# A change to a kernel

A Trainium2 kernel in Tile for eight cores. Each change is traced through the code before it is run; then its result is given, and at the end why.

## The inputs

From the reference program:

~~~python
D_MODEL = 1024
BATCH = 1
SEQ = 256
DEPTH = 2
HEAD_DIM = 64
A_HEADS = 6
A_KV_HEADS = 2
A_GROUP = A_HEADS // A_KV_HEADS
A_WIDTH = A_HEADS * HEAD_DIM
A_KV_DIM = A_KV_HEADS * HEAD_DIM
WINDOW = 128
BLOCK = 128
SSM_WIDTH = D_MODEL // 4
SSM_GROUP_CH = 16
SSM_GROUPS = SSM_WIDTH // SSM_GROUP_CH
SSM_STATE = 64
DT_MIN = 1e-3
DT_MAX = 1e-1
MLA_HEADS = 6
MLA_NOPE = 64
MLA_ROPE = 32
MLA_V = 64
MLA_Q_RANK = 192
MLA_KV_RANK = 128
MLA_WIDTH = MLA_HEADS * MLA_V
ROPE_BASE = 10000.0
MIX_WIDTH = A_WIDTH + SSM_WIDTH + MLA_WIDTH
IN_SIZES = [A_WIDTH, A_KV_DIM, A_KV_DIM, SSM_WIDTH, MLA_Q_RANK, MLA_KV_RANK, MLA_ROPE]
IN_COLS = sum(IN_SIZES)
N_EXPERT_GROUPS = 4
EXPERTS_PER_GROUP = 8
TOP_K = 2
D_EXPERT = D_MODEL // 4
EPS = 1e-6
NEG_INF = -1e30
kernel_name = "hymba_style_hybrid_encoder"
~~~

The reference program's inputs, by name, type and shape, before any split over the cores:

~~~text
x: bfloat16 [1, 256, 1024]
ln1_g: bfloat16 [2, 1024]
w_in: bfloat16 [2, 1024, 1248]
attn_sink: bfloat16 [2, 6]
ssm_lam_re: bfloat16 [2, 2, 16, 64]
ssm_lam_im: bfloat16 [2, 2, 16, 64]
ssm_log_dt: bfloat16 [2, 2, 16]
ssm_b_re: bfloat16 [2, 2, 16, 64, 16]
ssm_b_im: bfloat16 [2, 2, 16, 64, 16]
ssm_c_re: bfloat16 [2, 2, 16, 16, 64]
ssm_c_im: bfloat16 [2, 2, 16, 16, 64]
ssm_d: bfloat16 [2, 256]
ssm_w_glu: bfloat16 [2, 256, 512]
ssm_b_glu: bfloat16 [2, 512]
mla_q_norm_g: bfloat16 [2, 192]
mla_w_uq: bfloat16 [2, 192, 576]
mla_kv_norm_g: bfloat16 [2, 128]
mla_w_ukv: bfloat16 [2, 128, 768]
out_g_attn: bfloat16 [2, 384]
out_g_ssm: bfloat16 [2, 256]
out_g_mla: bfloat16 [2, 384]
w_out: bfloat16 [2, 1024, 1024]
ln2_g: bfloat16 [2, 1024]
w_router_group: bfloat16 [2, 1024, 4]
b_router_group: bfloat16 [2, 4]
w_router_expert: bfloat16 [2, 1024, 32]
b_router_expert: bfloat16 [2, 32]
w_gate: bfloat16 [2, 4, 8, 1024, 256]
w_up: bfloat16 [2, 4, 8, 1024, 256]
w_down: bfloat16 [2, 4, 8, 256, 1024]
final_g: bfloat16 [1024]
~~~

## The kernel

This version passes the check below. Parts that the changes do not touch are left out, as marked.

~~~python
import math
import concourse.bass as bass
import concourse.tile as tile
from concourse import mybir
ALL = [list(range(8))]
R8 = ("core_a", "core_b", "hbm")
BF = mybir.dt.bfloat16
F32 = mybir.dt.float32
FH = mybir.dt.float16
ALU = mybir.AluOpType
ACT = mybir.ActivationFunctionType
AX = mybir.AxisListType.X
EPS = 1e-6
RND = 12582912.0
# ... lines 15 to 34 left out
def bc(ap, axis, n):
    a = ap.unsqueeze(axis)
    s = list(a.shape)
    s[axis] = n
    return a.broadcast_to(s)
def kernel(tc: tile.TileContext, ins: dict, outs: list) -> None:
    nc = tc.nc
    V, S, G, T, D = nc.vector, nc.scalar, nc.gpsimd, nc.tensor, nc.sync
# ... lines 43 to 53 left out
    with tc.sbuf_pool(name="cst", bufs=1) as cp, \
# ... lines 55 to 83 left out
        W = []
        for l in range(2):
            w = {}
            w["src"] = ins["w_in"][l].rearrange("(k p) n -> p k n", p=128)
            W.append(w)
        def load_win(l, gate=None):
            w = W[l]
# ... lines 91 to 93 left out
            if gate is not None:
                G.tensor_copy(win[0:1, 0, 0:768:32], gate.broadcast_to([1, 24]))
# ... lines 96 to 115 left out
        dume = cp.tile([1, 2], F32, name="dume")
        G.memset(dume[:], 0.0)
        with tc.issue_after(iln.ins):
            S.activation(out=dume[:, 1:2], in_=dume[:, 0:1], func=ACT.Exp)
# ... lines 120 to 130 left out
        def load_wglu(l):
            w = W[l]
# ... lines 133 to 136 left out
        def load_exp(l, e, gate=None, part=3):
            w = W[l]
# ... lines 139 to 142 left out
            if gate is not None:
                G.tensor_copy(wg[0:1, 0, 0:1], gate)
# ... lines 145 to 150 left out
        def load_small(l):
            w = W[l]
# ... lines 153 to 156 left out
        def load_out(l):
            w = W[l]
# ... lines 159 to 182 left out
        wu01, wd01 = load_exp(0, 1, part=1)
        ident = cp.tile([128, 128], BF, name="ident")
        G.memset(ident[:], 1.0)
        G.affine_select(out=ident[:], in_=ident[:], pattern=[[1, 128]], compare_op=ALU.is_equal,
                        fill=0.0, base=0, channel_multiplier=-1)
# ... lines 188 to 213 left out
        V.tensor_copy(gl1[32:36, :].rearrange("r (g p) -> r g p", g=2), bc(ldt[32:36, :], 2, 64))
# ... lines 215 to 217 left out
        V.tensor_scalar(out=rang[64:96, 1, :], in0=ps_r[64:96, :], scalar1=0.25, scalar2=None, op0=ALU.add)
        V.tensor_scalar(out=rrnd[64:96], in0=rang[64:96], scalar1=RND, scalar2=-RND, op0=ALU.add, op1=ALU.add)
        irs = V.tensor_tensor(out=rang[64:96], in0=rang[64:96], in1=rrnd[64:96], op=ALU.subtract)
# ... lines 221 to 225 left out
        nv = cp.tile([128, 2, 69], F32, name="nv")
        G.iota(nv[:, 0, 0:5], pattern=[[1, 5]], base=0, channel_multiplier=0, allow_small_or_imprecise_dtypes=True)
        G.iota(nv[:, 1, 0:5], pattern=[[-1, 5]], base=4, channel_multiplier=0, allow_small_or_imprecise_dtypes=True)
        for d in range(2):
            G.iota(nv[:, d, 5:69], pattern=[[4, 64]], base=0, channel_multiplier=0,
# ... lines 231 to 261 left out
        S.activation(out=nsq[:], in_=xin[:, 0, :], func=ACT.Square, scale=1.0 / 32, accum_out=ms0[:, 0:1])
        nsq2 = tp.tile([128, 1024], BF, name="nsq2", tag="osq")
        S.activation(out=nsq2[:], in_=xin[:, 1, :], func=ACT.Square, scale=1.0 / 32, accum_out=ms0[:, 1:2])
# ... lines 265 to 274 left out
        G.tensor_scalar(out=mse[:], in0=ms0[:], scalar1=EPS, scalar2=None, op0=ALU.add)
# ... lines 276 to 282 left out
        sm = cp.tile([128, 16, 4], F32, name="sm")
        dtv, lrd, vcy, den, nr, fr, fi, t0, t1 = (sm[:, i, :] for i in range(9))
        def ld(ap):
            return ap.rearrange("p (l d) n -> p l d n", l=2)
        S.activation(out=dtv, in_=gt1[:, 32:36], func=ACT.Exp)
        V.tensor_tensor(out=lrd, in0=lre, in1=dtv, op=ALU.mult)
        V.scalar_tensor_tensor(out=vcy, in0=lim, scalar=1.0 / (2 * math.pi), in1=dtv, op0=ALU.mult, op1=ALU.mult)
        mg = cp.tile([128, 4, 5], F32, name="mg")
        V.tensor_tensor(out=ld(mg[:]), in0=ld(bc(lrd, 2, 5)), in1=bc(nv[:, :, 0:5], 1, 2), op=ALU.mult)
        img = S.activation(out=mg[:], in_=mg[:], func=ACT.Exp)
        sc5 = cp.tile([128, 2, 4, 5], F32, name="sc5")
# ... lines 294 to 305 stand in the diff
            V.tensor_scalar(out=xg[:, k, :], in0=px[0][:, k, :], scalar1=gt1[:, k:k + 1], scalar2=None, op0=ALU.mult)
            ixa = S.activation(out=xg[:, 4 + k, :], in_=px[1][:, k, :], func=ACT.Copy, scale=gt1[:, 4 + k:5 + k])
        with tc.issue_after(img.ins), tc.issue_after(ixa.ins):
            S.activation(out=rope[64:96], in_=rang[64:96], func=ACT.Sin, scale=6.283185)
            is5 = S.activation(out=sc5[:], in_=ang5[:], func=ACT.Sin, scale=6.283185)
        selw = tp.tile([128, 384], F32, name="selw", tag="kr")
        G.memset(selw[:], 1.0)
        G.affine_select(out=selw[:], in_=selw[:], pattern=[[1, 384]], compare_op=ALU.is_equal,
                        fill=0.0, base=-128, channel_multiplier=-1)
        sel = cp.tile([128, 2, 64], F32, name="sel")
        for t in range(2):
# ... lines 317 to 319 left out
        V.tensor_scalar(out=selh[:], in0=sel[:], scalar1=0.125, scalar2=None, op0=ALU.mult)
        selE = cp.tile([128, 2, 64], F32, name="selE")
        V.tensor_scalar(out=selE[:], in0=sel[:], scalar1=EPS, scalar2=None, op0=ALU.mult)
        idE = cp.tile([128, 128], F32, name="idE")
        G.tensor_scalar(out=idE[:], in0=ident[:], scalar1=EPS, scalar2=None, op0=ALU.mult)
        ropeq = cp.tile([96, 2, 64], F32, name="ropeq")
        V.tensor_copy(ropeq[:], rope[:, :, bass.ds(qb64, 64)])
# ... lines 327 to 332 left out
        RSI = {}
# ... lines 334 to 340 left out
        def rs_rows(mse, rsh, prs):
            rsb = tp.tile([128, 256], F32, name="rsb")
            irb = V.tensor_copy(rsb[:], prs[:])
            RSI["rsb"] = irb
# ... lines 345 to 357 left out
        def sumsq_cols(sq, after):
# ... lines 359 to 364 left out
            V.tensor_scalar(out=mse[:], in0=pcol[:], scalar1=EPS, scalar2=None, op0=ALU.add)
# ... lines 366 to 372 left out
        def project(win, xg, sq):
# ... lines 374 to 399 left out
            RSI["pj"] = m_
# ... lines 401 to 416 left out
        def mixer_ckv(l, pC, mse):
# ... lines 418 to 425 left out
            if l == 0:
                with tc.issue_after(ifi.ins):
                    V.scalar_tensor_tensor(out=mk[:], in0=mse[:], scalar=EPS, in1=pck[:], op0=ALU.mult, op1=ALU.add)
# ... lines 429 to 433 left out
        def rk_spread(rkh):
            prk = ps("b", (128, 256))
            for t in range(2):
                RSI["prk"] = T.matmul(prk[:, 128 * t:128 * t + 128], lhsT=rkh[:, t:t + 1].broadcast_to([128, 128]), rhs=identh[:],
# ... lines 438 to 443 left out
        rotk(W[0])
        PR = project(W[0]["win"], xg, None)
# ... lines 446 to 463 left out
        pQ0, xq0 = project_q(W[0]["win"], xg)
        project_qa(W[0]["win"], pQ0, xq0)
        PR = PR + (pQ0,)
        m4t = []
        for l in range(2):
            m4 = cp.tile([128, 2, 2, 64], F32, name=f"m4{l}")
            for d in range(2):
                G.tensor_copy(m4[:, d], bc(mg[:, 2 * l + d, 4:5] if d == 0 else mg[:, 2 * l + d, 0:1], 1, 2).broadcast_to([128, 2, 64]))
# ... lines 472 to 474 left out
        V.tensor_tensor(out=an[:, 0], in0=mg[:], in1=sc5[:, 1], op=ALU.mult)
        V.tensor_tensor(out=an[:, 1], in0=mg[:], in1=sc5[:, 0], op=ALU.mult)
# ... lines 477 to 480 left out
        V.tensor_scalar(out=nr, in0=a1r, scalar1=-1.0, scalar2=None, op0=ALU.add)
        V.tensor_tensor(out=den, in0=lre, in1=lre, op=ALU.mult)
        V.tensor_tensor(out=t0, in0=lim, in1=lim, op=ALU.mult)
        V.tensor_tensor(out=den, in0=den, in1=t0, op=ALU.add)
        V.reciprocal(out=den, in_=den)
        V.tensor_tensor(out=fr, in0=nr, in1=lre, op=ALU.mult)
        V.tensor_tensor(out=t0, in0=a1i, in1=lim, op=ALU.mult)
        V.tensor_tensor(out=fr, in0=fr, in1=t0, op=ALU.add)
        V.tensor_tensor(out=fr, in0=fr, in1=den, op=ALU.mult)
        V.tensor_tensor(out=fi, in0=a1i, in1=lre, op=ALU.mult)
        V.tensor_tensor(out=t1, in0=nr, in1=lim, op=ALU.mult)
        V.tensor_tensor(out=fi, in0=fi, in1=t1, op=ALU.subtract)
        ifi = V.tensor_tensor(out=fi, in0=fi, in1=den, op=ALU.mult)
        with tc.issue_after(img.ins), tc.issue_after(is5.ins):
            S.activation(out=wtab2[:], in_=wtab[:], func=ACT.Abs)
            S.activation(out=wtab[:], in_=wtab2[:], func=ACT.Relu, scale=1e30, bias=wlim[:, 0:1])
        CK0 = mixer_ckv(0, PR[2], mse)
        rqpow, iqsq = [], []
        def ssm_in(l, vt):
            pW = ps("b", (128, 2, 2, 64))
            for d in range(2):
                for ri in range(2):
                    for j in range(4):
                        pWl = T.matmul(pW[:, d, ri, :], lhsT=vt[:, d, ri, j, :], rhs=uj[:, d, j, :], start=j == 0, stop=j == 3)
            return pW, pWl
        def rq_spread(rqh):
            prq = ps("b", (96, 64))
            T.matmul(prq[:], lhsT=rqh[:].broadcast_to([64, 96]), rhs=identh[0:64, 0:64], start=True, stop=True)
            return prq
        def ssm_rot(l, pW, after=None):
            csn = sc[:, 1, 2 * l:2 * l + 2, :]
            ssn = sc[:, 0, 2 * l:2 * l + 2, :]
            r1 = tp.tile([128, 2, 2, 64], F32, name="r1")
            r2 = tp.tile([128, 2, 2, 64], F32, name="r2")
            with (tc.issue_after(after.ins) if after else tc.issue_after(SMv[0].ins)):
                V.tensor_tensor(out=r1[:], in0=pW[:], in1=bc(csn, 2, 2), op=ALU.mult)
            RSI["r2"] = V.tensor_tensor(out=r2[:], in0=pW[:], in1=bc(ssn, 2, 2), op=ALU.mult)
            return r1, r2
        def wz_make(r1, r2):
            wz = tp.tile([128, 2, 2, 64], F32, name="wz")
            V.tensor_tensor(out=wz[:, :, 0], in0=r1[:, :, 0], in1=r2[:, :, 1], op=ALU.add)
            return wz, V.tensor_tensor(out=wz[:, :, 1], in0=r1[:, :, 1], in1=r2[:, :, 0], op=ALU.subtract)
        def mixer_pre(l, ckr, pA, pB, pC, pQ, mse, rsb, rsq_):
# ... lines 524 to 527 left out
            else:
                with tc.issue_after(RSI["rsb"].ins):
                    RSI["bT"] = V.tensor_tensor(out=bT[:], in0=pB[:], in1=rsr, op=ALU.mult)
# ... lines 531 to 534 left out
            with tc.issue_after(RSI['rsb'].ins if l else iuj.ins):
                (G if l else V).tensor_tensor(out=ropes[64:96], in0=rope[64:96], in1=bc(rsb[64:96, 0:256], 1, 2), op=ALU.mult)
            kr = tp.tile([96, 2, 256], F32, name="kr")
            if l == 0:
                iuj = iang
# ... lines 540 to 546 left out
            if l:
                RSI["pW"] = ssm_in(l, SM[l][0])
                RSI["r"] = ssm_rot(l, RSI["pW"][0], ikr)
                RSI["wz"] = wz_make(*RSI["r"])
            kM = tp.tile([96, 3, 256], FH, name="kM")
            with (tc.issue_after(icm.ins) if l == 0 else tc.issue_after(RSI["bT"].ins)):
              G.tensor_tensor(out=kM[64:96, 0], in0=kr[64:96, 0], in1=kr[64:96, 1], op=ALU.add)
            if l == 0:
                S.copy(kM[64:96, 1:3, :], bc(kM[64:96, 0, :], 1, 2))
# ... lines 556 to 559 left out
            iq_ = S.activation(out=qsq[:], in_=pQ[1][:], func=ACT.Square, scale=192.0 ** -0.5)
# ... lines 561 to 571 left out
            if l == 0:
# ... lines 573 to 575 left out
                with tc.issue_after(iang.ins):
                    ckr = ck_fin(pC, rkb)
            else:
                with tc.issue_after(ipq.ins), tc.issue_after(RSI["pW"][1].ins), tc.issue_after(imq.ins):
                    rkb, prk = rk_spread(ckr)
                    S.copy(rkb[:], prk[:])
                with tc.issue_after(RSI["r2"].ins):
                    ckr = ck_fin(pC, rkb)
                with tc.issue_after(RSI["prk"].ins):
                    project_qa(W[1]["win"], pQ, RSI["xq"])
                with tc.issue_after(imq.ins):
                    S.copy(kM[64:96, 1:3, :], bc(kM[64:96, 0, :], 1, 2))
# ... lines 588 to 593 left out
            prq = rq_spread(rqh) if l else rqh
            qT = tp.tile([64, 3, 64], FH, name="qT")
            with tc.issue_after(iuj.ins):
              V.tensor_tensor(out=qT[:], in0=pQ[0][:], in1=bc(rsq_[:], 1, 3), op=ALU.mult)
            return ckr, bT, kM, kT, cqr, prq, qT
# ... lines 599 to 603 left out
        S.activation(out=qgs[:], in_=gt[:, 54:58], func=ACT.Copy, scale=96.0 ** -0.5)
# ... lines 605 to 614 left out
        frb, fib = bc(fr, 2, 16), bc(fi, 2, 16)
        V.tensor_tensor(out=bb[:, 0], in0=bri[:, 0], in1=frb, op=ALU.mult)
        V.tensor_tensor(out=bt[:, 0], in0=bri[:, 1], in1=fib, op=ALU.mult)
        V.tensor_tensor(out=bb[:, 1], in0=bri[:, 1], in1=frb, op=ALU.mult)
        V.tensor_tensor(out=bt[:, 1], in0=bri[:, 0], in1=fib, op=ALU.mult)
        for ri, op in ((0, ALU.subtract), (1, ALU.add)):
            for g in range(2):
                p_ = slice(64 * g, 64 * g + 64)
# ... lines 623 to 629 left out
        anr0, ani0 = bc(an[:, 0, 0:2], 3, 32), bc(an[:, 1, 0:2], 3, 32)
        csr, csi = bc(ct[:, 0, 0:2], 2, 5), bc(ct[:, 1, 0:2], 2, 5)
# ... lines 632 to 636 left out
        def ssm_mul(l, E, E2):
# ... lines 638 to 641 left out
            ls = slice(2 * l, 2 * l + 2)
# ... lines 643 to 647 left out
            o0, o1, r0, r1 = po_[:, 0], po_[:, 1], ro_[:, 0], ro_[:, 1]
            p0, p1, q0, q1 = pp_[:, 0], pp_[:, 1], qq_[:, 0], qq_[:, 1]
            anr, ani = bc(an[:, 0, ls], 3, 32), bc(an[:, 1, ls], 3, 32)
            def cmul(E, src, p0, p1, q0, q1, dr, di, neg):
                sr = bc(src[:, 0, ls], 2, 5)
                si = bc(src[:, 1, ls], 2, 5)
                E.tensor_tensor(out=p0, in0=sr, in1=anr, op=ALU.mult)
                E.tensor_tensor(out=p1, in0=si, in1=ani, op=ALU.mult)
                E.tensor_tensor(out=dr, in0=p0, in1=p1, op=ALU.subtract)
                if neg is not None:
                    E.tensor_tensor(out=neg, in0=p1, in1=p0, op=ALU.subtract)
                E.tensor_tensor(out=q0, in0=sr, in1=ani, op=ALU.mult)
                E.tensor_tensor(out=q1, in0=si, in1=anr, op=ALU.mult)
                il_ = E.tensor_tensor(out=di, in0=q0, in1=q1, op=ALU.add)
                if neg is not None:
                    il_ = E.tensor_scalar(out=di, in0=di, scalar1=-1.0, scalar2=None, op0=ALU.mult)
                return il_
            ivb = cmul(E, bxv, p0, p1, q0, q1, va[:, 0], va[:, 1], None)
            if l == 0:
                with tc.issue_after(rkpow[0].ins):
                    E2.tensor_tensor(out=cpm[:, 0], in0=po0[:, 0], in1=po0[:, 1], op=ALU.subtract)
                    E2.tensor_tensor(out=cpm[:, 1], in0=po0[:, 1], in1=po0[:, 0], op=ALU.subtract)
                    E2.tensor_tensor(out=ro0[:, 0], in0=ro0[:, 0], in1=ro0[:, 1], op=ALU.add)
                    icm = E2.tensor_scalar(out=cpm[:, 2], in0=ro0[:, 0], scalar1=-1.0, scalar2=None, op0=ALU.mult)
                return va, cpm, icm, ivb
            cmul(E2, ct[:], o0, o1, r0, r1, cpm[:, 0], cpm[:, 2], cpm[:, 1])
# ... lines 674 to 680 stand in the diff
            for d in range(2):
                pv = ps("b", (32, 8, 128), BF)
                for ri in range(2):
                    for j in range(4):
                        idx = 3 - j if d == 0 else 4 - j
                        ipv = T.transpose(pv[:, ri * 4 + j, :], va[:, ri, d, idx, :], ident[:])
# ... lines 687 to 693 stand in the diff
            dg = cp.tile([32, 32], BF, name=f"dg{l}")
            V.tensor_scalar(out=dg[:], in0=ident[0:32, 0:32], scalar1=gt[0:32, goff["d"] + l:goff["d"] + l + 1],
                            scalar2=None, op0=ALU.mult)
            pt = ps("b", (32, 4, 128))
            if l == 0:
                RSI["pW0"] = ssm_in(0, vt)
                ipv = RSI["pW0"][1]
            with tc.issue_after(ipv.ins):
                for j in range(4):
                    T.matmul(pt[:, j, :], lhsT=dg[:], rhs=selp[:, 96 - 32 * j:224 - 32 * j], start=(j == 0), stop=False, skip_group_check=True)
                    for ri, cpi in ((0, 0), (1, 2)):
# ... lines 705 to 710 left out
            if l == 0:
                with tc.issue_after(RSI['isn'].ins):
# ... lines 713 to 715 left out
            if l == 0:
                RSI['tm0'] = itm
            return vt, tm, cpm
        def wprep(l, E):
            w = W[l]
            ukv = wp.tile([128, 3, 128], FH, name=f"ukv{l}")
            S.activation(out=ukv[:], in_=w["wukv"][:], func=ACT.Copy, scale=gt[:, goff["kvg"] + l:goff["kvg"] + l + 1])
            uq = wp.tile([96, 2, 288], FH, name=f"uq{l}")
            for j in range(2):
                S.activation(out=uq[:, j, :], in_=w["wuq"][:, j, 0:288], func=ACT.Copy,
                             scale=qgs[0:96, 2 * l + j:2 * l + j + 1])
            uqr = wp.tile([96, 2, 3, 96], FH, name=f"uqr{l}")
            (V if l == 0 else G).memset(uqr[:], 0.0)
            q3 = uq[:].rearrange("p j (i n) -> p j i n", i=3)
            for j in range(2):
                S.activation(out=uqr[:, j, :, 64:80], in_=q3[:, j, :, 80:96], func=ACT.Copy, scale=-1.0)
                S.copy(uqr[:, j, :, 80:96], q3[:, j, :, 64:80])
            w["ukv"], w["uq"], w["uqr"] = ukv, uq, uqr
        def wprep2(l):
            w = W[l]
            wo_ = wp.tile([128, 8, 128], FH, name="wo")
            w["wo"] = wo_
            ch, cs = goff["outh"] + 6 * l, goff["outs"] + 2 * l
            G.tensor_tensor(out=wo_[:, 0:6, :], in0=w["wout"][:, 0:6, :], in1=bc(gt[:, ch:ch + 6], 2, 128), op=ALU.mult)
            G.tensor_tensor(out=wo_[:, 6:8, :], in0=w["wout"][:, 6:8, :], in1=bc(gt[:, cs:cs + 2], 2, 128), op=ALU.mult)
            wr = w["wr"]
            wrf = tp.tile([128, 8, 13], F32, name="wrf")
            gcol = gt[:, goff["ln2"] + 8 * l:goff["ln2"] + 8 * l + 8]
            V.tensor_tensor(out=wrf[:, :, 0:4], in0=wr[:, :, 0:4], in1=bc(gcol, 2, 4), op=ALU.mult)
            V.tensor_tensor(out=wrf[:, :, 4:5], in0=wr[:, :, bass.ds(grp_v, 1)], in1=bc(gcol, 2, 1), op=ALU.mult)
            V.tensor_tensor(out=wrf[:, :, 5:9], in0=wr[:, :, bass.ds(e0_v, 4)], in1=bc(gcol, 2, 4), op=ALU.mult)
            V.tensor_tensor(out=wrf[:, :, 9:13], in0=wr[:, :, bass.ds(e1_v, 4)], in1=bc(gcol, 2, 4), op=ALU.mult)
            wrh = wp.tile([128, 2, 8, 13], FH, name=f"wrh{l}")
            V.tensor_copy(wrh[:, 0], wrf[:])
            V.tensor_tensor(out=wrh[:, 1], in0=wrf[:], in1=wrh[:, 0], op=ALU.subtract)
            w["wrh"] = wrh
        grp_v = V.snap(pid_v // 2)
        e0_v = V.snap((pid_v % 2) * 4 + 4)
# ... lines 754 to 759 left out
        with tc.issue_after(icm.ins):
            G.tensor_tensor(out=wtab[:], in0=wtab[:], in1=wtab2[:], op=ALU.add)
        def late_consts(iscan):
# ... lines 763 to 766 left out
            with tc.issue_after(iscan.ins):
# ... lines 768 to 773 left out
                bias = cp.tile([128, 2, 256], F32, name="bias")
                woff = V.snap(192 - (pid_v % 4) * 64)
                for i in range(2):
                    V.tensor_scalar(out=bias[:, i, :], in0=wtab[:, bass.ds(woff, 256)], scalar1=slo[:, i:i + 1],
                                    scalar2=None, op0=ALU.mult)
            return hb, gfo, bias
        xw = tp.tile([128, 2, 128], BF, name="xw")
        for l in range(2):
            w = W[l]
            win = w["win"]
            if l:
# ... lines 785 to 789 left out
                with tc.issue_after(RSI["pj"].ins):
                    pQ, RSI["xq"] = project_q(win, xg)
            if l == 0:
                ckr, bT, kM, kT, cqr, prq, qT = MX0
            else:
                ckr, bT, kM, kT, cqr, prq, qT = mixer_pre(l, ckr, pA, pB, pC, pQ, mse, rsb, rsq_)
            vt, tm, cpm = SM[l]
            if l == 0:
                pW, pWl = RSI["pW0"]
                with tc.issue_after(pWl.ins):
                    prq = rq_spread(prq)
            else:
                pW, pWl = RSI["pW"]
            csn = sc[:, 1, 2 * l:2 * l + 2, :]
            ssn = sc[:, 0, 2 * l:2 * l + 2, :]
            r1, r2 = ssm_rot(l, pW) if l == 0 else RSI["r"]
            wz = (RSI["wz"] if l else wz_make(r1, r2))[0]
            zz = tp.tile([128, 2, 2, 64], F32, name="zz")
            iscan = V.tensor_tensor_scan(out=zz[:].rearrange("p d r k -> p (d r k)"), data0=m4t[l][:].rearrange("p d r k -> p (d r k)"),
                                 data1=wz[:].rearrange("p d r k -> p (d r k)"), initial=0.0, op0=ALU.mult, op1=ALU.add)
            if l == 0:
                hb, gfo, bias = late_consts(iscan)
            for d in range(2):
                for xx, tab in ((x3, csn), (x4, ssn)):
                    o = xx[:, d, :, 1:65] if d == 0 else xx[:, d, :, 63::-1]
                    (G if d == 1 and xx is x4 else V).tensor_tensor(out=o, in0=zz[:, d], in1=bc(tab[:, d, :], 1, 2), op=ALU.mult)
# ... lines 816 to 818 left out
            for d in range(2):
                n0 = 1 if d == 0 else 0
                rsl = slice(0, 64) if d == 0 else slice(1, 65)
                for i, (ci, xx, ri) in enumerate(((0, x3, 0), (1, x4, 1), (2, x4, 0), (2, x3, 1))):
                    iy = T.matmul(pY[:], lhsT=cpm[:, ci, d, n0:n0 + 4, :].rearrange("p n c -> p (n c)"),
                             rhs=xx[:, d, ri, rsl], start=False, stop=(d == 1 and i == 3))
            with tc.issue_after(pWl.ins):
# ... lines 826 to 831 left out
                pKV = ps("a", (64, 2, 256))
                for i in range(2):
                    T.matmul(pKV[:, i, :], lhsT=w["ukv"][:, i, 0:64], rhs=ckr[:], start=True, stop=True)
                S.copy(kM[0:64, 0:2, :], pKV[:])
                pK3 = ps("a", (64, 256))
                T.matmul(pK3[:], lhsT=w["ukv"][:, 2, 0:64], rhs=ckr[:], start=True, stop=True)
                S.copy(kM[0:64, 2, :], pK3[:])
                pK2 = ps("a", (128, 2, 192))
                for t in range(2):
                    T.matmul(pK2[:, t, :], lhsT=ckr[:, 128 * t:128 * t + 128], rhs=w["ukv"][:, :, 64:128], start=True, stop=True)
                vM = tp.tile([128, 2, 192], FH, name="vM")
# ... lines 843 to 854 stand in the diff
            qM = tp.tile([96, 3, 64], FH, name="qM")
# ... lines 856 to 862 stand in the diff
            V.scalar_tensor_tensor(out=yg[:], in0=y2[:], scalar=1.0, in1=pY[:], op0=ALU.add, op1=ALU.mult)
# ... lines 864 to 873 stand in the diff
            T.matmul(sC[64:128, :], lhsT=qM[:, 2, :], rhs=kM[:, 2, :], start=True, stop=True)
            sB = ps("a", (128, 256))
            for i in range(2):
                isb = T.matmul(sB[64 * i:64 * i + 64, :], lhsT=qM[:, i, :], rhs=kM[:, i, :], start=True, stop=True)
            with tc.issue_after(isb.ins), tc.issue_after(iy.ins):
                warm(5 if l == 0 else 10, tm[:, 0:2, :].rearrange("p a b -> p (a b)"))
            mx = tp.tile([128, 3], F32, name="mx")
            sco = tp.tile([128, 2, 257], F32, name="sco")
            for j in range(2):
                G.tensor_copy(sco[:, j, 256:257], sinkt[:, l, 2 * j:2 * j + 1])
            nm = tp.tile([128, 3], F32, name="nm")
            with tc.issue_after(ist.ins if l else isq3.ins):
              V.tensor_tensor_reduce(out=sco[:, 0, 0:256], in0=sA[:], in1=bias[:, 0, :], scale=1.0, scalar=sinkt[:, l, 0:1],
                                   op0=ALU.add, op1=ALU.max, accum_out=mx[:, 0:1])
            V.tensor_scalar(out=nm[:, 0:1], in0=mx[:, 0:1], scalar1=-1.0, scalar2=None, op0=ALU.mult)
            V.tensor_tensor_reduce(out=sco[:, 1, 0:256], in0=sC[:], in1=bias[:, 1, :], scale=1.0, scalar=sinkt[:, l, 2:3],
                                   op0=ALU.add, op1=ALU.max, accum_out=mx[:, 2:3])
            V.reduce_max(out=mx[:, 1:2], in_=sB[:], axis=AX)
            V.tensor_scalar(out=nm[:, 1:3], in0=mx[:, 1:3], scalar1=-1.0, scalar2=None, op0=ALU.mult)
            pr = tp.tile([128, 3, 258], FH, name="pr")
            su = tp.tile([128, 3], F32, name="su")
            for i, s_ in enumerate((sco[:, 0], sB[:], sco[:, 1])):
              with tc.issue_after(itn.ins):
                S.activation(out=pr[:, i, 0:256 if i == 1 else 257], in_=s_, func=ACT.Exp, bias=nm[:, i:i + 1], accum_out=su[:, i:i + 1])
            yav = ya[:].rearrange("p (j g) k -> p j g k", g=2)
            pz = [ps("b", (128, 2, 256)) for _ in range(2)]
            for m in (2, 3, 0, 1):
                for g in range(2):
                    pzl = T.matmul(pz[m // 2][:, m % 2, :], lhsT=w["wglu"][:, g, 128 * m:128 * m + 128], rhs=yav[:, :, g, :],
                             start=g == 0, stop=g == 1)
            th = tp.tile([128, 2, 256], F32, name="th")
            for m in range(2):
                S.activation(out=th[:, m, :], in_=pz[1][:, m, :], func=ACT.Tanh, scale=0.25,
                             bias=hb[:, 4 * l + 2 + m:4 * l + 3 + m])
            for a_, b_ in ((0, 1), (1, 3)):
                V.reciprocal(out=su[:, a_:b_], in_=su[:, a_:b_])
            pT_ = [ps("a", (128, 3, 128), FH) for _ in range(2)]
            for i in range(3):
                V.tensor_scalar(out=pr[:, i, 0:256], in0=pr[:, i, 0:256], scalar1=su[:, i:i + 1], scalar2=None, op0=ALU.mult)
                with tc.issue_after(pzl.ins):
                    for t in range(2):
                        T.transpose(pT_[t][:, i, :], pr[:, i, 128 * t:128 * t + 128], identh[:])
            pTs = tp.tile([128, 2, 3, 128], FH, name="pTs")
            ipt = V.tensor_copy(pTs[:, 0], pT_[0][:])
            S.copy(pTs[:, 1], pT_[1][:])
            pO = ps("a", (128, 192))
            for t in range(2):
                va_ = vA[:, t].rearrange("p a b -> p (a b)")
                T.matmul(pO[0:64, 0:128], lhsT=va_, rhs=pTs[:, t, 0, :], start=t == 0, stop=t == 1)
            for t in range(2):
                va_ = vA[:, t].rearrange("p a b -> p (a b)")
                T.matmul(pO[0:64, 128:192], lhsT=va_, rhs=pTs[:, t, 2, 0:64], start=t == 0, stop=t == 1)
# ... lines 926 to 929 left out
            if l == 0:
                with tc.issue_after(ipt.ins):
                    V.tensor_copy(xw[:], xin[:, :, bass.ds(V.snap(pid_v * 128), 128)])
            if l == 0:
                pxo = ps("b", (128, 256), BF)
                for t in range(2):
                    T.transpose(pxo[:, 128 * t:128 * t + 128], xw[:, t, :], ident[:])
                xown = ap_.tile([128, 256], F32, name="xown")
                S.copy(xown[:], pxo[:])
            oT = ap_.tile([128, 192], FH, name="oT")
            V.tensor_copy(oT[:], pO[:])
# ... lines 941 to 947 stand in the diff
                V.tensor_scalar(out=vl[:, m, :], in0=pz[0][:, m, :], scalar1=0.5,
                                scalar2=gt[:, goff["bglu"] + 4 * l + m:goff["bglu"] + 4 * l + m + 1],
                                op0=ALU.mult, op1=ALU.add)
            os_ = tp.tile([128, 2, 256], FH, name="os_")
            for m in range(2):
                V.scalar_tensor_tensor(out=os_[:, m, :].rearrange("p (k j) -> p j k", j=4),
                                       in0=th[:, m, :].rearrange("p (j k) -> p j k", j=4), scalar=1.0,
                                       in1=vl[:, m, :].rearrange("p (j k) -> p j k", j=4), op0=ALU.add, op1=ALU.mult)
            ssq = tp.tile([128, 2, 256], BF, name="ssq")
            V.tensor_tensor(out=ssq[:], in0=os_[:], in1=os_[:], op=ALU.mult)
            pn3 = ps("b", (128, 2))
# ... lines 959 to 962 left out
            V.tensor_scalar(out=mss[:], in0=pn3[:], scalar1=4 * EPS, scalar2=None, op0=ALU.add)
# ... lines 964 to 976 left out
            with tc.issue_after(isq_.ins):
                for t in range(2):
                    S.activation(out=zt[:, 2, t, :], in_=pZS[:, t, :], func=ACT.Copy, scale=rss[:, t:t + 1])
# ... lines 980 to 986 left out
            V.tensor_scalar(out=mh[:], in0=pn4[:].rearrange("p t k -> p (t k)"), scalar1=1.0 / 384, scalar2=EPS,
                            op0=ALU.mult, op1=ALU.add)
# ... lines 989 to 999 left out
            for t in range(2):
                S.activation(out=zt[:, 0, t, :], in_=pZ[0][:, t, :], func=ACT.Copy, scale=rhh[:, t, 0:1])
                V.tensor_scalar(out=zt[:, 1, t, :], in0=pZ[1][:, t, :], scalar1=rhh[:, t, 1:2], scalar2=None, op0=ALU.mult)
            px1 = ps("b", (128, 256))
            for t in range(2):
                for c in (2, 0, 1):
                    ix1 = T.matmul(px1[:, 128 * t:128 * t + 128], lhsT=zt[:, c, t, :], rhs=identh[:], start=c == 2, stop=c == 1)
            with tc.issue_after(ix1.ins):
                warm(13, oall[:, 0, 0:4, :].rearrange("p b q -> p (b q)"))
            x1b = ap_.tile([128, 256], FH, name="x1b")
            V.tensor_tensor(out=x1b[:], in0=xown[:], in1=px1[:], op=ALU.add)
            x1 = ap_.tile([128, 256], F32, name="x1")
            ix1o = V.tensor_tensor(out=x1[:], in0=xown[:], in1=px1[:], op=ALU.add)
            b0 = 8 + 12 * l
            with tc.issue_after(ix1o.ins):
                V.tensor_copy(brt[:, l, 0:4], skr[:, b0:b0 + 4])
                V.tensor_copy(brt[:, l, 4:5], skr[:, bass.ds(V.snap(grp_v + b0), 1)])
                V.tensor_copy(brt[:, l, 5:9], skr[:, bass.ds(V.snap(e0_v + b0), 4)])
                V.tensor_copy(brt[:, l, 9:13], skr[:, bass.ds(V.snap(e1_v + b0), 4)])
            x1T = ap_.tile([128, 8, 256], FH, name="x1T")
            gather(x1T[:], x1b[:], "R p f -> S p R f")
            if l == 0:
                G.tensor_copy(wd01[0:1, 0, 0:1], x1T[0:1, 0, 0:1])
                w01 = D.dma_start(out=wd01[:], in_=ins["w_down"][0, 0, 1].rearrange("(k p) n -> p k n", p=128))
                with tc.issue_after(w01.ins):
                    load_exp(0, 2, x1T[0:1, 0, 0:1])
                with tc.issue_after(W[0]["last"].ins):
                    load_exp(0, 3)
                    load_small(1)
# ... lines 1029 to 1031 left out
            else:
                load_exp(1, 2, x1T[0:1, 0, 0:1])
                with tc.issue_after(W[1]["last"].ins):
                    load_exp(1, 3)
            x2g = gains(x1T, gt, goff["ln2"] + 8 * l)
            sq2 = squares(x1T)
            def gu(e, wi):
                pt_ = ps("a", (128, 2, 256))
                for m in range(2):
                    for k in range(8):
                        mm = T.matmul(pt_[:, m, :], lhsT=w["moe"][e][wi][:, k, 128 * m:128 * m + 128], rhs=x2g[:, k, :], start=k == 0, stop=k == 7)
                return pt_, mm
            def act_g(pG):
# ... lines 1045 to 1051 stand in the diff
                ug = tp.tile([128, 2, 256], FH, name="ug", bufs=2)
                V.tensor_tensor(out=ug[:], in0=pU_[:], in1=bc(rb2[:], 1, 2), op=ALU.mult)
                hu = tp.tile([128, 2, 256], FH, name="hu", bufs=3)
                V.tensor_tensor(out=hu[:], in0=sg[:], in1=ug[:], op=ALU.mult)
                return hu
            def up(e):
                pG, _ = gu(e, 0)
                sg = act_g(pG)
                pU_, _ = gu(e, 1)
                return act_u(sg, pU_)
            pL = ps("b", (128, 2, 2, 13))
# ... lines 1063 to 1070 left out
            pw_ = rsq(rs2[:], mse2[:])
# ... lines 1072 to 1083 left out
            for t in range(2):
                V.scalar_tensor_tensor(out=lg[:, t, :], in0=pL[:, t, 0, :], scalar=rs2[:, t:t + 1], in1=brt[:, l, :],
                                       op0=ALU.mult, op1=ALU.add)
                V.scalar_tensor_tensor(out=lg[:, t, :], in0=pL[:, t, 1, :], scalar=rs2[:, t:t + 1], in1=lg[:, t, :],
                                       op0=ALU.mult, op1=ALU.add)
            gm = tp.tile([128, 2], F32, name="gm")
            V.reduce_max(out=gm[:], in_=lg[:, :, 0:4], axis=AX)
# ... lines 1091 to 1094 left out
            V.tensor_tensor(out=ex[:, :, 0:5], in0=lg[:, :, 0:5], in1=bc(gm[:], 2, 5), op=ALU.subtract)
            V.tensor_tensor(out=ex[:, :, 5:13], in0=lg[:, :, 5:13], in1=bc(m8[:, :, 0], 2, 8), op=ALU.subtract)
            exx = tp.tile([128, 2, 13], F32, name="exx")
            S.activation(out=exx[:], in_=ex[:], func=ACT.Exp)
            tk = tp.tile([128, 2, 8], F32, name="tk")
            V.tensor_tensor(out=tk[:], in0=lg[:, :, 5:13], in1=bc(m8[:, :, 1], 2, 8), op=ALU.is_ge)
# ... lines 1101 to 1104 left out
            V.reduce_sum(out=gs[:], in_=exx[:, :, 0:4], axis=AX)
            gs2 = tp.tile([128, 2], F32, name="gs2")
            V.reduce_sum(out=gs2[:], in_=tk[:], axis=AX)
# ... lines 1108 to 1111 left out
            V.tensor_tensor(out=gh[:], in0=tk[:, :, 0:4], in1=bc(gs[:], 2, 4), op=ALU.mult)
            gr = tp.tile([128, 4, 256], FH, name="gr")
            for e2 in range(2):
                pg = ps("b", (128, 2, 256))
                for e in range(2):
                    for t in range(2):
                        T.matmul(pg[:, e, 128 * t:128 * t + 128],
                                 lhsT=gh[:, t, 2 * e2 + e:2 * e2 + e + 1].broadcast_to([128, 128]), rhs=identh[:],
                                 start=True, stop=True)
                V.tensor_copy(gr[:, 2 * e2:2 * e2 + 2, :], pg[:])
            py = [ps("b", (128, 2, 256)) for _ in range(4)]
            hus.append(up(2))
# ... lines 1124 to 1129 stand in the diff
                    for f in range(2):
                        lastmm = T.matmul(py[dt_ // 2][:, dt_ % 2, :], lhsT=w["moe"][e][2][:, f, 128 * dt_:128 * dt_ + 128], rhs=hh[:, f, :],
                                          start=(e == 0 and f == 0 and dt_ % 2 == 0), stop=(e == 3 and f == 1 and dt_ % 2 == 1), skip_group_check=True)
            if l == 0:
                with tc.issue_after(pw_.ins):
                    SMA = ssm_mul(1, G, G)
            ysb = ap_.tile([128, 8, 256], FH, name="ysb")
            for i in range(4):
                lastev2 = lastev if i else None
                lastev = (V.tensor_copy if i % 2 == 0 else S.copy)(ysb[:, 2 * i:2 * i + 2, :], py[i][:])
            if l == 0:
                with tc.issue_after(lastev.ins):
                    wprep(1, V)
                    rotk(W[1])
                    with tc.issue_after(lastmm.ins):
                        SM[1] = ssm_fin(1, *SMA)
                with tc.issue_after(lastev2.ins), tc.issue_after(pw_.ins):
                    wprep2(1)
# ... lines 1148 to 1155 left out
            if l == 0:
                x2b = ap_.tile([128, 256], FH, name="x2b")
                V.tensor_tensor(out=x2b[:], in0=x1[:], in1=pyr[:], op=ALU.add)
                xown = ap_.tile([128, 256], F32, name="xown")
                V.tensor_tensor(out=xown[:], in0=x1[:], in1=pyr[:], op=ALU.add)
# ... lines 1161 to 1163 left out
                with tc.issue_after(W[1]["last"].ins):
# ... lines 1165 to 1167 left out
        pgr = ps("a", (128, 128))
        T.matmul(pgr[:], lhsT=gfb[:].broadcast_to([128, 128]), rhs=ident[:], start=True, stop=True)
        grow = tp.tile([128, 128], F32, name="grow", tag="r1")
        V.tensor_copy(grow[:], pgr[:])
        x1l = tp.tile([128, 256], FH, name="x1l", tag="bT")
        V.tensor_tensor(out=x1l[:], in0=x1[:], in1=x1b[:], op=ALU.subtract)
        ptf = [ps("a", (128, 128)) for _ in range(2)]
        for t in range(2):
            T.matmul(ptf[t][:], lhsT=x1b[:, 128 * t:128 * t + 128], rhs=identh[:], start=True, stop=False)
            T.matmul(ptf[t][:], lhsT=x1l[:, 128 * t:128 * t + 128], rhs=identh[:], start=False, stop=False)
        warm(18, ysb[:, 0, :])
# ... lines 1179 to 1206 stand in the diff
~~~

## The check

Each version is built for the chip and then run in the instruction-level simulator with its race detector on. The run must end, and the outputs must be finite and agree with the reference within bounds. A version can fail by a data race, a semaphore race, a deadlock, NaN or inf, wrong values, a read of memory that it has not written, or a refusal by the build. The simulator fills memory that was never written with NaN and refuses most reads of bytes that still belong to an earlier tile. Tile gives a tile its slot at its first write; tiles of one tag take their slots in the order in which the code first writes them, while other ready work may be reordered; a deadlock over slots is found when the kernel is built.

## Change 1, to the kernel above

~~~diff
--- before.py
+++ after.py
@@ -294,12 +294,15 @@
         sc = cp.tile([128, 2, 4, 64], F32, name="sc")
         ang5 = tp.tile([128, 2, 4, 5], F32, name="ang5")
         ang = tp.tile([128, 2, 4, 64], F32, name="ang", tag="vl")
-        def angles(E, a, n0, n1, tag):
-            r_ = tp.tile([128, 2, 4, n1 - n0], F32, name="arnd" + tag, tag=tag)
-            E.tensor_tensor(out=ld(a[:, 0]), in0=ld(bc(vcy, 2, n1 - n0)), in1=bc(nv[:, :, n0:n1], 1, 2), op=ALU.mult)
-            E.tensor_scalar(out=a[:, 1], in0=a[:, 0], scalar1=0.25, scalar2=None, op0=ALU.add)
-            E.tensor_scalar(out=r_[:], in0=a[:], scalar1=RND, scalar2=-RND, op0=ALU.add, op1=ALU.add)
-            return E.tensor_tensor(out=a[:], in0=a[:], in1=r_[:], op=ALU.subtract)
+        def angles(E, a, n0, n1, tag, l0=0, l1=2, lb=0):
+            ls = slice(2 * (l0 - lb), 2 * (l1 - lb))
+            r_ = tp.tile([128, 2, 2 * (l1 - l0), n1 - n0], F32, name="arnd" + tag, tag=tag)
+            for l in range(l0, l1):
+                lv = slice(2 * l, 2 * l + 2)
+                E.tensor_tensor(out=a[:, 0, 2 * (l - lb):2 * (l - lb) + 2], in0=bc(vcy[:, lv], 2, n1 - n0), in1=nv[:, :, n0:n1], op=ALU.mult)
+            E.tensor_scalar(out=a[:, 1, ls], in0=a[:, 0, ls], scalar1=0.25, scalar2=None, op0=ALU.add)
+            E.tensor_scalar(out=r_[:], in0=a[:, :, ls], scalar1=RND, scalar2=-RND, op0=ALU.add, op1=ALU.add)
+            return E.tensor_tensor(out=a[:, :, ls], in0=a[:, :, ls], in1=r_[:], op=ALU.subtract)
         ia5 = angles(V, ang5, 0, 5, "arnd5")
         xg = tp.tile([128, 8, 256], FH, name="xg")
         for k in range(4):
@@ -674,7 +677,7 @@
             return va, cpm
         *SMA0, icm, ivb = ssm_mul(0, V, G)
         with tc.issue_after(ivb.ins):
-            iang = angles(V, ang, 5, 69, "sco")
+            iang = angles(V, ang, 5, 69, "sco", 0, 1)
         MX0 = mixer_pre(0, CK0, *PR, *RS0)
         def ssm_fin(l, va, cpm):
             vt, tm = vts[l]
@@ -687,7 +690,8 @@
                 iv_ = (V.tensor_copy if l == 0 and d == 1 else S.copy)(vt[0:32, d].rearrange("p r j s -> p (r j) s"), pv[:])
                 if l == 0 and d == 0:
                     with tc.issue_after(iv_.ins):
-                        S.activation(out=sc[:], in_=ang[:], func=ACT.Sin, scale=6.283185)
+                        RSI['sin0'] = S.activation(out=sc[:, :, 0:2], in_=ang[:, :, 0:2], func=ACT.Sin, scale=6.283185)
+                    with tc.issue_after(RSI['sin0'].ins):
                         RSI['isn'] = S.activation(out=dume[:, 1:2], in_=sc[0:1, 0, 0, 0:1], func=ACT.Exp)
             if l == 0:
                 SMv.append(iv_)
@@ -843,12 +847,13 @@
                 S.copy(vM[:], pK2[:])
                 pV = ps("a", (128, 2, 128), FH)
                 for t in range(2):
-                  with tc.issue_after(iy.ins if l else pWl.ins):
+                  with tc.issue_after(iy.ins):
                     T.transpose(pV[:, t, :], bT[:, 128 * t:128 * t + 128], identh[:])
                 vA = tp.tile([128, 2, 2, 32], FH, name="vA")
                 S.copy(vA[:], pV[:].rearrange("p t (b c) -> p t b c", b=2)[:, :, :, 32:64])
             rqs = tp.tile([96, 2, 64], F32, name="rqs")
-            V.tensor_tensor(out=rqs[:], in0=ropeq[:], in1=bc(prq[:], 1, 2), op=ALU.mult)
+            with tc.issue_after(iscan.ins):
+              V.tensor_tensor(out=rqs[:], in0=ropeq[:], in1=bc(prq[:], 1, 2), op=ALU.mult)
             qa = tp.tile([96, 2, 3, 64], F32, name="qa")
             V.tensor_tensor(out=qa[:, 0], in0=pU[:, 0], in1=bc(rqs[:, 1, :], 1, 3), op=ALU.mult)
             V.tensor_tensor(out=qa[:, 1], in0=pU[:, 1], in1=bc(rqs[:, 0, :], 1, 3), op=ALU.mult)
@@ -856,7 +861,7 @@
             isq3 = V.tensor_tensor(out=qM[:], in0=qa[:, 0], in1=qa[:, 1], op=ALU.add)
             y2 = tp.tile([128, 64], F32, name="y2")
             S.activation(out=y2[:], in_=pY[:], func=ACT.Square)
-            with tc.issue_after(isq3.ins if l else pWl.ins):
+            with tc.issue_after(isq3.ins):
               ist = V.scalar_tensor_tensor(out=y2[:], in0=y2[:], scalar=1.0 / 0.044715, in1=pY[:], op0=ALU.add, op1=ALU.mult)
             itn = S.activation(out=y2[:], in_=y2[:], func=ACT.Tanh, scale=0.044715 * math.sqrt(2 / math.pi))
             yg = ap_.tile([128, 64], FH, name="yg")
@@ -864,10 +869,10 @@
             ya = ap_.tile([128, 8, 64], FH, name="ya")
             gather(ya[:], yg[:], "R (a c) k -> S (R c) a k", sizes={"a": 8})
             if l == 0:
-                G.tensor_copy(wu01[0:1, 0, 0:1], ya[0:1, 0, 0:1])
+                RSI['gate'] = G.tensor_copy(wu01[0:1, 0, 0:1], ya[0:1, 0, 0:1])
                 w["last"] = D.dma_start(out=wu01[:], in_=ins["w_up"][0, 0, 1].rearrange("(k p) n -> p k n", p=128))
             sA = ps("a", (128, 256))
-            with tc.issue_after(iy.ins if l else pWl.ins):
+            with tc.issue_after(iy.ins):
               T.matmul(sA[:], lhsT=qT[:, 0:2, :].rearrange("p i q -> p (i q)"), rhs=kT[:], start=True, stop=True)
             sC = ps("a", (128, 256))
             T.matmul(sC[0:64, :], lhsT=qT[:, 2, :], rhs=kT[:], start=True, stop=True)
@@ -941,7 +946,8 @@
             oall = ap_.tile([128, 3, 8, 64], FH, name="oall")
             gather(oall[:], oT[:], "R p (i q) -> S p i R q", sizes={"i": 3})
             if l == 0:
-                wprep2(0)
+                with tc.issue_after(RSI['gate'].ins), tc.issue_after(ipt.ins):
+                    wprep2(0)
             vl = tp.tile([128, 2, 256], F32, name="vl")
             for m in range(2):
               with tc.issue_after(ipt.ins):
@@ -1045,7 +1051,7 @@
                 sgi = tp.tile([128, 2, 256], FH, name="sgi", bufs=2)
                 V.tensor_tensor(out=sgi[:], in0=pG[:], in1=bc(rb2[:], 1, 2), op=ALU.mult)
                 sg = tp.tile([128, 2, 256], FH, name="sg", bufs=2)
-                S.activation(out=sg[:], in_=sgi[:], func=ACT.Tanh, scale=0.5)
+                RSI['tanh'] = S.activation(out=sg[:], in_=sgi[:], func=ACT.Tanh, scale=0.5)
                 V.scalar_tensor_tensor(out=sg[:], in0=sg[:], scalar=1.0, in1=sgi[:], op0=ALU.add, op1=ALU.mult)
                 return sg
             def act_u(sg, pU_):
@@ -1124,6 +1130,13 @@
             for e in range(4):
                 if e == 2:
                     hus.append(up(3))
+                    if l == 0:
+                        with tc.issue_after(pw_.ins):
+                            ang1 = tp.tile([128, 2, 2, 64], F32, name="ang1", tag="r1")
+                            angles(G, ang1, 5, 69, "r2", 1, 2, 1)
+                        with tc.issue_after(RSI['tanh'].ins):
+                            S.activation(out=sc[:, :, 2:4], in_=ang1[:], func=ACT.Sin, scale=6.283185)
+                            isn1 = S.activation(out=dume[:, 1:2], in_=sc[0:1, 0, 2, 0:1], func=ACT.Exp)
                 hh = tp.tile([128, 2, 256], FH, name="hh", bufs=2)
                 V.tensor_tensor(out=hh[:], in0=hus[e][:], in1=bc(gr[:, e, :], 1, 2), op=ALU.mult)
                 for dt_ in range(8):
@@ -1179,28 +1192,26 @@
         for t in range(2):
             for r in range(8):
                 T.matmul(ptf[t][:], lhsT=yrec[:, r, 128 * t:128 * t + 128], rhs=identh[:], start=False, stop=r == 7)
-        pcs = tp.tile([128, 2], F32, name="pcs")
         sqf = tp.tile([128, 256], BF, name="sqf", tag="csq")
         pay = ap_.tile([128, 260], FH, name="pay")
+        pcs = pay[:, 256:260].bitcast(F32)
         for t in range(2):
             S.activation(out=sqf[:, 128 * t:128 * t + 128], in_=ptf[t][:], func=ACT.Square, scale=1.0 / 32, accum_out=pcs[:, t:t + 1])
             V.tensor_tensor(out=pay[:, 128 * t:128 * t + 128], in0=ptf[t][:], in1=grow[:], op=ALU.mult)
-        V.tensor_copy(pay[:, 256:258], pcs[:])
-        V.tensor_tensor(out=pay[:, 258:260], in0=pcs[:], in1=pay[:, 256:258], op=ALU.subtract)
         pall = ap_.tile([128, 8, 260], FH, name="pall")
         gather(pall[:], pay[:], "R p f -> S p R f")
-        sf = tp.tile([128, 4], F32, name="sf")
-        V.reduce_sum(out=sf[:], in_=pall[:, :, 256:260].rearrange("p r f -> p f r"), axis=AX)
+        sf = tp.tile([128, 2], F32, name="sf")
+        V.reduce_sum(out=sf[:], in_=pall[:, :, 256:260].bitcast(F32).rearrange("p r f -> p f r"), axis=AX)
         mf = tp.tile([128, 2], F32, name="mf")
-        V.scalar_tensor_tensor(out=mf[:], in0=sf[:, 0:2], scalar=EPS, in1=sf[:, 2:4], op0=ALU.add, op1=ALU.add)
+        V.tensor_scalar(out=mf[:], in0=sf[:], scalar1=EPS, scalar2=None, op0=ALU.add)
         rf = tp.tile([128, 2], F32, name="rf")
         rsq(rf[:], mf[:])
         xo = ap_.tile([128, 2, 1024], BF, name="xin", tag="ysb")
         for t in range(2):
             o = xo[:, t, :].rearrange("p (r d) -> p r d", r=8)
             i_ = pall[:, :, 128 * t:128 * t + 128]
-            if t == 0:
-                V.tensor_scalar(out=o, in0=i_, scalar1=rf[:, t:t + 1], scalar2=None, op0=ALU.mult)
-            else:
-                S.activation(out=o, in_=i_, func=ACT.Copy, scale=rf[:, t:t + 1])
+            c0 = 8 if t == 0 else 4
+            V.tensor_scalar(out=o[:, 0:c0], in0=i_[:, 0:c0], scalar1=rf[:, t:t + 1], scalar2=None, op0=ALU.mult)
+            if t:
+                S.activation(out=o[:, 4:8], in_=i_[:, 4:8], func=ACT.Copy, scale=rf[:, t:t + 1])
             (D if t == 0 else S).dma_start(out=out[0, 128 * t:128 * t + 128, :], in_=xo[:, t, :])
~~~

### Trace

1. Hunks in order.
 - H1: `angles` gains `l0, l1, lb`, a per-layer loop, and a smaller `r_`.
 - H2: layer 0's call fills only `ang` rows 0:2, with `r_` in tag "sco".
 - H3: the first Sin writes only `sc[:, :, 0:2]`; the dummy Exp follows `sin0`.
 - H4: the `pV` transposes follow `iy` in both layers; `rqs` follows `iscan`.
 - H5: `ist` follows `isq3` in both layers.
 - H6: the `wu01` gate copy is kept in `RSI['gate']`; `sA` follows `iy`.
 - H7: `wprep2(0)` follows the gate (G) and `ipt` (V).
 - H8: the Tanh is kept in `RSI['tanh']`.
 - H9: in layer 0 at `e == 2`, `ang1` (tag "r1") and `r_` (tag "r2") are made on G, then Sin writes `sc[:, :, 2:4]`, then a dummy Exp.
 - H10: `pcs` becomes an fp32 view of `pay[:, 256:260]`; the tail sums two fp32 columns; the last scaling is split between V and S.

2. H1 shapes, for `ang5`: `ls = slice(0, 4)` and `r_` is [128,2,4,5]. The trips are l=0 (columns 0:2) and l=1 (columns 2:4). Each has `bc(vcy[:, lv], 2, 5)` = [128,2,5] against `nv[:, :, 0:5]` = [128,2,5]. The old `ld` form paired column 2l+d with `nv[:, d]`, and so does the new one. `RND` gets the same two adds. The values are equal.

3. H2: `l0=0, l1=1, lb=0` gives `ls = slice(0, 2)` and `r_` [128,2,2,64], 1024 bytes per partition in a tag whose `sco` takes 2·257·4 = 2056. `ang` columns 2:4 are now never written. Does anything read them? The printed readers are `angles` with `ls` and the Sin on `ang[:, :, 0:2]`. Both stay inside the written half, so no NaN fill is read.

4. H3: who reads `sc` before columns 2:4 exist? Layer 0 reads `sc[:, 1, 0:2, :]` and `sc[:, 0, 0:2, :]`; the Exp reads `sc[0:1, 0, 0, 0:1]`, which is in 0:2. `x3` and `x4` use `csn`/`ssn` of the same slice. Apart from H9's own dummy Exp, which reads column 2 behind the Sin, layer 1's `2*l:2*l + 2` = 2:4 is first read in `ssm_rot(1, ...)`, called from `mixer_pre(1, ...)`, in the second trip of the layer loop. `sin0` and the dummy Exp are both on S, and that edge points backwards.

5. H9, writer of columns 2:4: `angles(G, ang1, 5, 69, "r2", 1, 2, 1)`. Only l=1 is taken: `lv = slice(2, 4)`, destination `2*(1-1):2` = 0:2, `ls = slice(0, 2)`. `ang1` is [128,2,2,64], so row 0 gets [128,2,64], row 1 gets it plus 0.25, and `r_` is [128,2,2,64]. All of `ang1` is written before `S.activation(out=sc[:, :, 2:4], in_=ang1[:], ...)`, whose shapes agree at [128,2,2,64]. The values after subtraction lie within about ±0.5, as before. `vcy` and `nv` are in the constant pool, in SBUF, so G may read them. Each Pool instruction reads the same partitions it wrote, so each Q7 core reads its own data.

6. Tags "r1" and "r2": does the new pair meet a slot held for ever? First writes in code order are layer 0 `r1`/`r2` (`ssm_rot`), then `ang1`/`r_` in layer 0's MoE, then layer 1 `r1`/`r2`, then `grow`. Layer 0's pair has its last read in `wz_make(0)`, far upstream of the MoE. `ang1` is last read by the Sin and `r_` by the G subtraction; neither waits on layer 1. All four tiles of the two tags are 1024 bytes. Even with one slot each, the chain runs forward.

7. Could the S edge close a cycle? The Sin follows the Tanh of `up(3)`, traced just above it, and G's angles, whose edge is on `pw_`, the same edge that `SMA` already takes. The Tanh waits on `sgi`, and so on `pG` and `rb2`. None of these needs layer 1's `sc`. Later S copies of `ysb` wait on `py`, also not on the Sin's result. No cycle is visible.

8. H4, `rqs` after `iscan`: `prq` stays in a PSUM "b" slot until then. Does `iscan` need a "b" tile first written after `prq`? Its inputs are `m4t[l]` and `wz`; `wz` comes from `r1`, `r2` and thus `pW`. In layer 0 `pW` is written in `ssm_fin`, before `rq_spread`, which itself follows `pWl`. In layer 1 `pW` and `wz` come in `mixer_pre` ahead of `prq`. The scan can run with `prq` held, so the wait ends. The scan is on V, as is `rqs`, so the edge takes effect.

9. `iy` edges in layer 0: `pV` and `sA` now wait behind the last matmul into `pY`. `iy` needs `cpm`, `x3`, `x4`, hence `zz` and `sc[:, :, 0:2]`. Do those need `vA` or `sA`? `vA` feeds `pO`, and `sA` feeds the softmax; both are downstream of `pY` in code and feed nothing in the scan. The code order of "a" first writes (`pKV`, `pK3`, `pK2`, `pV`, `sA`, `sC`, `sB`) is unchanged. Layer 1 had these edges already, and layer 0's extra `late_consts(iscan)` makes `bias`, which `iy` does not read.

10. H5: `isq3` needs `qa`, hence `pU` and `rqs`; `rqs` needs `iscan`. `ist` needs the Square of `pY`. `isq3` uses nothing from `y2`. The later reduce in layer 0 is also behind `isq3`. The order is acyclic on V.

11. H7: `wprep2(0)` holds G work (`wo_`) and V work (`wrf`, `wrh`). The gate reads `ya`, which the gather delivers from `yg`; `ipt` reads `pT_[0]`. Does either need `wo` or `wrh`? `yg`, `pr` and `pT_` are upstream of the output projection and the router, so no. `RSI['gate']` is set in the layer 0 branch before its use in the layer 0 branch.

12. H10, view: `pay` has 260 half elements, 520 bytes. Columns 256:260 start at byte 512, a multiple of 4 as the Trainium skill requires of an SBUF operand's start. Four halves give [128,2] fp32; the row step 260 halves to 130. For `pall`, row step 2080 becomes 1040 and block step 260 becomes 130; bytes 520·r + 512 are multiples of 4. `accum_out=pcs[:, t:t + 1]` covers bytes 512:516 and 516:520. V writes bytes 0:256 and 256:512. All 520 bytes are written before `gather(pall[:], pay[:], ...)`, and no S write overlaps a V write.

13. Does the gather carry fp32 bits intact? It is called with half tiles on both ends and matching dtype, so a byte copy keeps them. Some low halves read as fp16 have an all-ones exponent: about one pattern in 32, over 128·2 values per core, so such patterns will occur. If the movement only copies, nothing computes on them as fp16: `sf` reads the fp32 view, and the scalings read columns 0:256. The body of `gather` is left out, and so is whether a moved fp16 pattern is examined for NaN. This stays the open point.

14. Sum: `sf[p, f]` = Σ over r of fp32 `pcs`; `mf = sf + EPS`. Before, a high half plus a residual half gave the same to rounding. The input and output are fp32, so no low-precision reduction is formed.

15. Last scaling: t=0 has `c0 = 8` and V does all eight blocks. t=1 has V on 0:4 and S on 4:8, disjoint and complete. The S-queue DMA of `xo[:, 1, :]` reads both, and Tile tracks both writers. Shapes are [128,4,128] on each side.

16. Forecast. No certain fault follows from the printed lines. The riskiest new accesses are the fp32 bits in a half tile, with `pall[:, :, 256:260].bitcast(F32)` closing the values provided the gather copies bytes, and the late `sc[:, :, 2:4]`, closed by the Sin standing before layer 1's `ssm_rot`. A NaN alarm on moved fp16 patterns is the main alternative; a slot deadlock from the new edges is next. The version is expected to pass.

Verdict before the run: it passes the check (chance of passing: 77 in 100).

### Result

The version produced NaN or inf.

~~~text
concourse.bass_interp.WorkerFailure: Worker process crashed during simulation: 1 (exit code 1), 2 (exit code 1), 3 (exit code 1), 4 (exit code 1), 5 (exit code 1), 6 (exit code 1), 7 (exit code 1), 8 (exit code 1)
Worker 1 raised bass_rust.NonfiniteError: pay_2375 has 4 nan elements, 0.01201923076923077%
(The other workers' errors are in this exception's `raised`, and on stderr.)
~~~

## Trying a fix

Step 13 left this fault open. The 4 NaN elements, 0.0120% of 128·260 = 33280, are raw fp32 halves of `pcs` read as fp16 in `pay`. A repair needs a finite payload view: `pay` and `pall` declared fp32 keep the unsplit sums, where restoring the split would undo the change.

~~~diff
--- before.py
+++ after.py
@@ -1194,13 +1194,15 @@
                 T.matmul(ptf[t][:], lhsT=yrec[:, r, 128 * t:128 * t + 128], rhs=identh[:], start=False, stop=r == 7)
         sqf = tp.tile([128, 256], BF, name="sqf", tag="csq")
-        pay = ap_.tile([128, 260], FH, name="pay")
-        pcs = pay[:, 256:260].bitcast(F32)
+        pay = ap_.tile([128, 130], F32, name="pay")
+        payh = pay[:].bitcast(FH)
+        pcs = pay[:, 128:130]
         for t in range(2):
             S.activation(out=sqf[:, 128 * t:128 * t + 128], in_=ptf[t][:], func=ACT.Square, scale=1.0 / 32, accum_out=pcs[:, t:t + 1])
-            V.tensor_tensor(out=pay[:, 128 * t:128 * t + 128], in0=ptf[t][:], in1=grow[:], op=ALU.mult)
-        pall = ap_.tile([128, 8, 260], FH, name="pall")
+            V.tensor_tensor(out=payh[:, 128 * t:128 * t + 128], in0=ptf[t][:], in1=grow[:], op=ALU.mult)
+        pall = ap_.tile([128, 8, 130], F32, name="pall")
+        pallh = pall[:].bitcast(FH)
         gather(pall[:], pay[:], "R p f -> S p R f")
         sf = tp.tile([128, 2], F32, name="sf")
-        V.reduce_sum(out=sf[:], in_=pall[:, :, 256:260].bitcast(F32).rearrange("p r f -> p f r"), axis=AX)
+        V.reduce_sum(out=sf[:], in_=pall[:, :, 128:130].rearrange("p r f -> p f r"), axis=AX)
         mf = tp.tile([128, 2], F32, name="mf")
         V.tensor_scalar(out=mf[:], in0=sf[:], scalar1=EPS, scalar2=None, op0=ALU.add)
@@ -1210,5 +1212,5 @@
         for t in range(2):
             o = xo[:, t, :].rearrange("p (r d) -> p r d", r=8)
-            i_ = pall[:, :, 128 * t:128 * t + 128]
+            i_ = pallh[:, :, 128 * t:128 * t + 128]
             c0 = 8 if t == 0 else 4
             V.tensor_scalar(out=o[:, 0:c0], in0=i_[:, 0:c0], scalar1=rf[:, t:t + 1], scalar2=None, op0=ALU.mult)
~~~

The two sums are ordinary fp32 values. A pair of finite fp16 values cannot form a nonfinite fp32 word, because that would need all five exponent bits of the upper half set. The byte sizes, 520 per row and 4160 per `pall` partition, are unchanged. The new risk is the left-out body of `gather`, whose other printed calls pass fp16 tiles, and the narrowing `bitcast` of whole tiles. A later fault in the rest of the tail could also have been hidden. Chance of passing: 80 in 100.

The patched version passed the check.

The run confirms that the check accepts `pay` and `pall` declared fp32, and that the left-out body of `gather` takes them. It was not run on a chip. The patch only quiets the check: the same bytes are stored, moved and read, and no part of the change is given up. "restoring the split would undo the change" is too wide: the split belongs to H10, one of ten hunks. No hunk was tested alone.

## Why change 1 failed

What decides the case is a rule of the simulator, seen in the two runs: data must be finite in the dtype in which the checked access takes it. The runs do not part the tile's declared dtype from that of the argument of `gather`. Before the change, a rounded part and a residual were both real fp16 numbers.

On a chip only the checker objects: the printed code reads these columns through the fp32 view, and the scalings read columns 0:256 (not run).

The trace in hindsight. Step 13 reached the cause and then set it aside. It counted "about one pattern in 32, over 128·2 values per core, so such patterns will occur", yet leaned on "nothing computes on them as fp16" and left the rest open behind the body of `gather`. The forecast relied on a moved fp16 pattern not being examined for NaN. The check's own list, which names "NaN or inf" as a failure beside "wrong values", together with a tile declared `pay = ap_.tile([128, 260], FH, name="pay")`, called for weighing the data as fp16. A near-certain pattern deserved far more weight than a part of the 23 chances in 100 left for failing.

Step 12's alignment and coverage hold, and the patched version keeps that byte layout, but they settle bytes, not what the bytes mean as fp16. Step 6 says that all four tiles of the two tags are 1024 bytes; `grow`, a fifth that it lists itself, in "r1", is 128·4 = 512, which changes nothing.

To carry over. When a change stores fp32 bits in an fp16 tile through a bitcast, read each half as fp16: about one random lower half in 32 is nonfinite, and this simulator can report it where the data are taken as fp16, even if the later reader uses the fp32 view.
